# A change to a kernel

A Trainium2 kernel in raw Bass. Each change is traced through the code before it is run; then its result is given, and at the end why.

## The inputs

From the reference program:

~~~python
D_MODEL = 1024
BATCH = 1
SEQ = 256
DEPTH = 2
SSD_EXPAND = 2
SSD_INNER = SSD_EXPAND * D_MODEL
SSD_HEAD_DIM = 64
SSD_HEADS = SSD_INNER // SSD_HEAD_DIM
SSD_GROUPS = 4
SSD_STATE = 128
SSD_CONV = 5
SSD_CHUNK = 128
SSD_CONV_CH = SSD_INNER + 2 * SSD_GROUPS * SSD_STATE
DIFF_HEAD_DIM = 64
DIFF_HEADS = D_MODEL // (2 * DIFF_HEAD_DIM)
DIFF_WIDTH = DIFF_HEADS * 2 * DIFF_HEAD_DIM
Q_BLOCK = 128
ROPE_THETA = 10000.0
MEM_TOKENS = 256
CROSS_HEADS = 4
CROSS_HEAD_DIM = D_MODEL // CROSS_HEADS
CROSS_WIDTH = CROSS_HEADS * CROSS_HEAD_DIM
N_BRANCH = 3
IN_COLS = (SSD_INNER + SSD_CONV_CH + 2 * SSD_HEADS + 4 * DIFF_WIDTH
           + 2 * CROSS_WIDTH + N_BRANCH * D_MODEL)
DEEPNORM_ALPHA = (2 * DEPTH) ** 0.25
DEEPNORM_BETA = (8 * DEPTH) ** -0.25
NORM_EPS = 1e-5
N_META = 16
CONV_GROUPS = 8
CONV_GROUP_DIM = 64
D_CONV = CONV_GROUPS * CONV_GROUP_DIM
CONV_WIDTH = 3
MLA_HEADS = 8
QK_NOPE = 64
QK_ROPE = 32
V_HEAD = 64
Q_LORA = 256
KV_LORA = 128
NEG_INF = -1e30
def setup_inputs(seed=0):
    out = dict(first_inputs(seed))
    for name, value in second_inputs(seed + 1).items():
        if name != "x":
            out[name + "_2"] = value
    return out
def setup_inputs(seed=0):
    import zlib
    import numpy as np
    out = dict(_drawn_inputs(seed))
    spreads = {}
    factors = {'mem': 6.403,
     'conv_b': 8.0,
     'd_skip': 8.0,
     'ssd_norm_w': 8.0,
     'diff_lam': 8.0,
     'diff_norm_w': 8.0,
     'w_mem_kv': 6.037,
     'w_br_cross': 6.103,
     'gate_b': 8.0,
     'ln_g': 3.697,
     'ln_b': 3.611,
     'mix_b_gate_2': 8.0,
     'q_norm_g_2': 8.0,
     'kv_norm_g_2': 8.0}
    for name, (base, spread) in spreads.items():
        noise = np.random.default_rng([zlib.crc32(name.encode()), seed]).standard_normal(out[name].shape)
        drawn = base * np.exp(spread * noise) if base else spread * noise
        out[name] = __import__('jax').numpy.asarray(drawn.astype(out[name].dtype))
    for name, factor in factors.items():
        out[name] = (out[name] * factor).astype(out[name].dtype)
    return out
~~~

## The kernel

This version passes the check below. Parts that the changes do not touch are left out, as marked.

~~~python
import math
from contextlib import ExitStack
import concourse.bass as bass
from concourse import mybir
import numpy as np
F32 = mybir.dt.float32
F32R = mybir.dt.float32r
I32 = mybir.dt.int32
ACT = mybir.ActivationFunctionType
ALU = mybir.AluOpType
AXX = mybir.AxisListType.X
ds = bass.ds
P = 128
D = 1024
KT = D // P
DEPTH = 2
SEQ = 256
META = 16
TOK2 = META + SEQ
# ... lines 20 to 132 left out
def build(nc, a):
    ctx = ExitStack()
    with ctx:
# ... lines 136 to 146 left out
        xT = sb("xT", [P, KT, TOK2])
# ... lines 148 to 178 left out
        ps = [ctx.enter_context(nc.psum_tensor(f"ps{i}", [P, 512], F32)) for i in range(8)]
# ... lines 180 to 241 left out
        qk_raw, qk = cut(4, SEQ), cut(4, SEQ)
        rope_t = cut(2, SEQ)
        v_tok, mv_tok = cut(2, SEQ), cut(2, SEQ)
        cqk = cut(4, SEQ)
        dg, cg_t, cg_s = cut(2, SEQ), cut(2, SEQ), cut(2, SEQ)
        prob = [cut(2, SEQ) for _ in range(4)]
        p_mixT = [cut(2, SEQ) for _ in range(2)]
        pc, pcT = cut(2, SEQ), cut(2, SEQ)
        o_sq, o_rs, o_rs2, o_n = (p.rearrange("p a s -> p (a s)") for p in prob)
        cut = Cut(8192)
        part = cut(6, SEQ)
        m_sum = cut(2, SEQ)
        cut = Cut()
        part2, m_sum2 = cut(4, TOK2), cut(2, TOK2)
        cut = Cut()
        squares = cut(KT, TOK2)
        x_sum, off_sum, sq_sum = cut(2, TOK2), cut(1, TOK2)[:, 0, :], cut(2, TOK2)
        off2, rstd, rstd_in = cut(1, TOK2)[:, 0, :], cut(1, TOK2)[:, 0, :], cut(1, TOK2)[:, 0, :]
        ff_t, ff_g, ff_h = cut(2, TOK2), cut(2, TOK2), cut(2, TOK2)
        cut = Cut()
        b_in, c_in, cu = cut(4, TOK2), cut(4, TOK2), cut(4, TOK2 + 4)
        lat_raw, lat, lat_rs = cut(3, TOK2), cut(3, TOK2), cut(3, TOK2)
        kr_raw, kr_t, k_head = cut(1, TOK2)[:, 0, :], cut(2, TOK2), cut(2, TOK2)
        q_rot, q_head = cut(2, TOK2), cut(2, TOK2)
        v2_tok = cut(3, 2 * VH)
        s_m, s_m2 = cut(2, 3 * P), cut(2, TOK2)
        p_h, p_h2, pT = view(scratch, 0, 2, 3 * P), view(scratch, 4 * TOK2, 2, TOK2), view(scratch, 8 * TOK2, 2, 432)
        out_tok = view(big, 0, 2, D)
        ident_in = sem("ident_in")
        x_in = [sem(f"x_half_in{h}") for h in range(2)]
        mem_in = [sem(f"mem_half_in{h}") for h in range(2)]
        pos_in = sem("positions_in")
        tabs_in = sem("tabs_in")
        rows_in = sem("conv_rows_in")
        late_rows_in = sem("late_rows_in")
        w_dt_in = sem("w_dt_in")
        rot_in = [sem("q_rotated_in"), sem("k_rotated_in")]
        wr = [sem(f"weights_in{i}") for i in range(RAW + 1)]
        hi_ready = sem("weights_hi_ready")
        lo_ready = sem("weights_lo_ready")
        gd = sem("tile_done")
        gf = [sem(f"bank_free{i}") for i in range(2)]
        out_done = sem("out_done")
        params_in = sem("params_in")
        names = ("idle_ready skip_ready mem_turned mem_ready x_turned xT_ready rows_turned rows_free late_turned late_free dt_hi_ready dt_lo_ready x_hi_ready mem_hi_ready rope_ready x_ready dt_done dt_pre dt_exp a_ready row_done row_hi row_ready cum_ready sel_ready rows_cleared first_tap conv_acc "
                 "conv_tanh conv_ready xs_turned xdt_ready cb_done bc_done expo_ready decay_ready w_ready y_done "
                 "y_gated y_squared sq_added ssq_done ssd_sum ssd_rs ssd_ready "
# ... lines 289 to 295 stand in the diff
        S = {n: sem(n) for n in names.split()}
        block = ctx.enter_context(nc.Block())
        def rows(w):
            return w.rearrange("l (k p) c -> l p k c", p=P)
        W = {n: rows(a[n]) for n in ("w_in", "w_mem_kv", "w_br_ssd", "w_br_diff", "w_br_cross", "w_out",
                                     "ffn1_w_up_2", "ffn1_w_down_2", "ffn2_w_up_2", "ffn2_w_down_2", "mix_w_in_2", "w_uq_2",
                                     "w_ukv_2", "w_br_conv_2", "w_br_mla_2", "w_o_2")}
        def wcols(name, l, k0, nk, c, n):
            return W[name][ds(l, 1), :, k0:k0 + nk, ds(c, n)].rearrange("l p k c -> p (l k) c")
        @block.sync
        def _(sp):
            def const_cols(c, n, s):
                sp.dma_start(const[:, c:c + n], a["constants"][:, c:c + n]).then_inc(s, 16)
            def load(s, dst, src):
                sp.dma_start(dst, src).then_inc(s, 16)
            def spread(src):
                return src.unsqueeze(0).to_broadcast([P, src.shape[0]])
            const_cols(K_ID, P, ident_in)
            load(pos_in, pos_i, spread(a["positions"][0]))
            const_cols(K_INV, 5, pos_in)
            for src, dst, s in ((a["mem"][0], mem_tok, mem_in), (a["x"][0], x_tok, x_in)):
                for h in range(2):
                    c = slice(h * (D // 2), (h + 1) * (D // 2))
                    sp.dma_start(dst[:, :, c], src.rearrange("(t p) d -> p t d", p=P)[:, :, c]).then_inc(s[h], 16)
            def early_params():
                load(rows_in, rows_a[0:PA_ROWS, :, :], a["conv_w"].rearrange("l k (t p) -> (k t) l p", p=P))
                for at, src in ((PB_CONVB, a["conv_b"]), (PB_NORM, a["ssd_norm_w"]), (PB_LNG, a["ln_g"]),
                                (PB_LNB, a["ln_b"]), (PB_DNW, a["diff_norm_w"])):
                    n = src.shape[1] // P
                    load(rows_in, rows_b[at:at + n, :, :], src.rearrange("l (t p) -> t l p", p=P))
                load(rows_in, rows_b[PB_GATE:PB_GATE + 24, :, :], a["gate_b"].rearrange("l b (t p) -> (b t) l p", p=P))
            def late_params():
                const_cols(P, K_INV - P, tabs_in)
                const_cols(K_SUB, P, tabs_in)
                for l in range(DEPTH):
                    load(w_dt_in, w_dt[:, l, :, :], a["w_in"][l].rearrange("(k p) c -> p k c", p=P)[:, :, DT0:DT0 + 64])
                    if l == 0:
                        for dst, src in ((neg_a, a["a_log"]), (dt_bias, a["dt_bias"])):
                            load(params_in, dst.rearrange("p l n -> p (l n)"), spread(src.rearrange("l d h -> (l d h)")))
                        load(params_in, skip_all.rearrange("p l n -> p (l n)"), spread(a["d_skip"].rearrange("l h -> (l h)")))
                        load(params_in, lam_in.rearrange("p l n -> p (l n)"), spread(a["diff_lam"].rearrange("l a b -> (l a b)")))
                for at, src in ((PC_LNG, a["ln_g_2"]), (PC_LNB, a["ln_b_2"]), (PC_GATE, a["mix_b_gate_2"]),
                                (PC_CONV, a["conv_w_2"])):
                    n = src.shape[1] * src.shape[2] // P
                    load(late_rows_in, rows_c[at:at + n, :, :], src.rearrange("l b (t p) -> (b t) l p", p=P))
                for at, src in ((PC_QN, a["q_norm_g_2"]), (PC_KVN, a["kv_norm_g_2"])):
                    n = src.shape[1] // P
# ... lines 343 to 358 left out
            for l in range(DEPTH):
                L = l * L1_Q
                for g in range(GROUPS):
# ... lines 362 to 368 left out
                    if g == 0:
                        if l == 0:
                            sp.wait_ge(S["mem_ready"], 4)
                        else:
                            sp.wait_ge(S["merged_ready"], l * 4)
# ... lines 374 to 383 left out
                with sp.Fori(0, 4) as i:
                    Q = L + i * 2 + C_Q
                    cols(Q, 0, l, "w_br_ssd", i * 256)
                    cols(Q, 1, l, "w_br_ssd", i * 256, wk=KT)
                    cols(Q, 2, l, "w_br_diff", i * 256)
                    cols(Q, 3, l, "w_br_cross", i * 256)
                for u in range(4):
                    cols(L + D_Q, u, l, "w_out", u * 256)
            def feed_forward(l, Q, up, down):
                with sp.Fori(0, FT // 2) as i:
                    for u in range(2):
                        cols(Q + i, u, l, up, u * D_FF + i * 256)
                with sp.Fori(0, 2) as i:
                    for u in range(6):
                        cols(Q + i * 3 + DN_Q, u, l, down, (u // 3) * 256 + i * 512, (u % 3) * 8, DOWN_KT[u % 3])
            with sp.Fori(0, DEPTH) as l:
                L = l * L2_Q + BASE2_Q
                feed_forward(l, L, "ffn1_w_up_2", "ffn1_w_down_2")
                cols(L + M1_Q, 0, l, "mix_w_in_2", CQ2)
                halves(L + M1_Q, 1, l, "mix_w_in_2", CKV2, CKV2 + P - NOPE)
                for u in range(6):
                    cols(L + M1_Q, 2 + u, l, "mix_w_in_2", u * 256)
                with sp.Fori(0, 4) as i:
                    Q = L + i + M3_Q
                    cols(Q, 0, l, "mix_w_in_2", G2 + i * 512)
                    cols(Q, 1, l, "mix_w_in_2", G2 + 256 + i * 512)
                    sp.wait_ge(gd, l * (2 * L2_H) + i * 10 + (2 * (BASE2_H + M3_H) - 4))
                    for h in range(2):
                        for to, of, n in ((0, 0, QD), (QD, QD - ROPE // 2, ROPE // 2), (QD + ROPE // 2, NOPE, ROPE // 2)):
                            sp.dma_start(w_uq[:, :, h * P + to:h * P + to + n],
                                         wcols("w_uq_2", l, 0, 2, i * (2 * QD) + (h * QD + of), n)).then_inc(S["mla_weights"], 16)
                    sp.dma_start(w_ukv, wcols("w_ukv_2", l, 0, 1, i * 256, 256)).then_inc(S["mla_weights"], 16)
                with sp.Fori(0, 2) as i:
                    for u in range(2):
                        c = u * 256 + i * 512
                        unit(L + i + M4_Q, u, l, (0, 4, 0, 2 * P, "w_br_conv_2", 0, c), (4, 4, 0, 2 * P, "w_br_mla_2", 0, c))
                for u in range(4):
                    cols(L + M5_Q, u, l, "w_o_2", u * 256)
                feed_forward(l, L + F2_Q, "ffn2_w_up_2", "ffn2_w_down_2")
            sp.wait_ge(S["out_copied_act"], 1)
            sp.dma_start(a["out"][0, 0:P, 0:512], out_tok[:, 0, 0:512]).then_inc(out_done, 16)
            sp.wait_ge(S["out_copied_dve"], 1)
            sp.dma_start(a["out"][0, P:2 * P, 0:512], out_tok[:, 1, 0:512]).then_inc(out_done, 16)
            sp.wait_ge(S["out_copied_act"], 2)
            sp.dma_start(a["out"][0, 0:P, 512:D], out_tok[:, 0, 512:D]).then_inc(out_done, 16)
            sp.wait_ge(S["out_copied_dve"], 2)
            sp.dma_start(a["out"][0, P:2 * P, 512:D], out_tok[:, 1, 512:D]).then_inc(out_done, 16)
# ... lines 431 to 437 stand in the diff
                    x = xT[:, o, TOK2 - n:TOK2]
                    m = pool.tensor_tensor(x, x, norm_bias[:, o:o + 1].to_broadcast([P, n]), ALU.add)
                m.then_inc(S["x_full"], 1)
            pool.memset(idle, 0.0).then_inc(S["idle_ready"], 1)
            pool.wait_ge(params_in, 16 * 4)
            for l in range(DEPTH):
                for h in range(2):
                    pool.drain()
                    pool.tensor_copy(skip[h * 64:(h + 1) * 64, l, :],
                                     skip_all[h * 64:(h + 1) * 64, l, :].rearrange("p (t h) -> p h t", h=2)[:, h, :])
            pool.drain()
            pool.sem_inc(S["skip_ready"], 1)
            with pool.Fori(0, DEPTH) as l:
                pool.drain()
                pool.memset(cum_rows[2 * SSD_HEADS:P, :].bitcast(F32), 0.0).then_inc(S["rows_cleared"], 1)
                pool.drain()
                pool.memset(y_sum[:, :], 0.0)
                with pool.Fori(0, 4 * GROUPS // 2) as p:
                    for t in range(2):
                        pool.drain()
                        pool.wait_ge(S["y_squared"], l * 16 + p * 2 + t + 1)
                        pool.tensor_tensor(y_sum[:, :], y_sum[:, :], y_sq[:, t, :], ALU.add).then_inc(S["sq_added"], 1)
                add_bias(l, SEQ)
# ... lines 461 to 466 stand in the diff
            def bank(T, k):
                pe.wait_ge(gf[k % 2], T + k // 2 + 1)
            def tile(T, k, out, pairs):
                bank(T, k)
                n = len(pairs)
                for j, (w, x) in enumerate(pairs):
                    m = mm(out, w, x, start=(j == 0), stop=(j == n - 1))
                return m.then_inc(gd, 1)
            def read(T, k):
                pe.wait_ge(gf[k % 2], T + k // 2 + 2)
            def split(Q, p):
                pe.wait_ge(lo_ready, 4 * Q + p + 1 + LO_CREDIT)
            def passes(out, s, j, x, xj, first, last):
                wh, wl, xh, xl = w_hi[:, s, j, :], w_lo[:, s, j, :], x[0][:, xj, :], x[1][:, xj, :]
                mm(out, wh, xh, start=first, stop=False)
                mm(out, wh, xl, start=False, stop=False)
                return mm(out, wl, xh, start=False, stop=last)
            def proj(Q, T, k, p, x, n=SEQ, j0=0, nk=KT, own=None):
                if own is None:
                    bank(T, k)
                split(Q, p)
                out = (own or ps[k % 2])[:, 0:n]
                for j in range(j0, j0 + nk):
                    m = passes(out, p % PARTS, j, x, j, j == j0, j == j0 + nk - 1)
                return m.then_inc(gd, 1)
            x1 = (x_hi[:, :, META:TOK2], x_lo[:, :, META:TOK2])
            x2 = (x_hi, x_lo)
            mem = (mem_hi, mem_lo)
            y1, y2, hidden = (y_hi, y_lo), (y2_hi, y2_lo), (h_hi, h_lo)
            def first_three(Q, T, x, ready, n):
                for o in range(2):
                    bank(T, o)
                for o in range(3):
                    split(Q, o)
                outs = (ps[0][:, 0:n], ps[1][:, 0:n], ps[6][:, 0:n])
                for j in range(KT):
                    pe.wait_ge(S["x_hi_ready"], ready + j + 1)
                    for o, out in enumerate(outs):
                        mm(out, w_hi[:, o, j, :], x[0][:, j, :], start=(j == 0), stop=False)
                    for o, out in enumerate(outs):
                        mm(out, w_lo[:, o, j, :], x[0][:, j, :], start=False, stop=False)
                    pe.wait_ge(S["x_ready"], ready + j + 1)
                    for o, out in enumerate(outs):
                        m = mm(out, w_hi[:, o, j, :], x[1][:, j, :], start=False, stop=(j == KT - 1))
                        if j == KT - 1:
                            m.then_inc(gd, 1)
            def mean_tiles(NL, n):
                pe.wait_ge(S["x_summed"], NL + 1)
                mm(ps[2][:, 0:n], const[:, K_SUB:K_SUB + P], x_sum[:, 0, 0:n], start=True, stop=True).then_inc(S["mean_done"], 1)
            def off_first(NL, n):
                pe.wait_ge(S["off_summed"], NL + 1)
                mm(ps[4][:, 0:n], const[:, K_MEAN:K_MEAN + P], off_sum[:, 0:n], start=True, stop=False)
                quarter_sums(2, off_sum[:, 0:n], n, True, False)
# ... lines 520 to 526 left out
            def square_first(NL, n):
                pe.wait_ge(S["sq_summed"], NL + 1)
                quarter_sums(3, sq_sum[:, 0, 0:n], n, True, False)
            def off_part(T, o, n):
                read(T, o)
                quarter_sums(2, xT[:, o, TOK2 - n:TOK2], n, False, o == KT - 1, "off_rows_done")
                m = mm(ps[4][:, 0:n], const[:, K_MEAN:K_MEAN + P], xT[:, o, TOK2 - n:TOK2], start=False, stop=(o == KT - 1))
                if o == KT - 1:
                    m.then_inc(S["off_done"], 1)
            def square_part(NL, o, n):
                pe.wait_ge(S["sq_ready"], NL * 6 + o - 1)
                quarter_sums(3, squares[:, o, 0:n], n, False, o == KT - 1, "var_done")
# ... lines 539 to 541 left out
            def last_sums(T, NL, n):
# ... lines 543 to 547 left out
                pe.wait_ge(S["rstd_made"], NL + 1)
                q = n // 4
                for g in range(4):
                    mm(ps[2][:, g * q:(g + 1) * q], const[:, K_ID + 32 * g:K_ID + 32 * g + 1].to_broadcast([P, P]), rstd[:, 0:q],
                       start=True, stop=True).then_inc(S["rstd_spread"], 1)
# ... lines 553 to 606 left out
            for l in range(DEPTH):
# ... lines 608 to 777 left out
                with pe.Fori(0, 4) as i:
                    Q, T = L + i * 2 + C_Q, LH + i * 3 + C_H
                    for u in range(2):
                        for o in range(2):
# ... lines 782 to 784 left out
                            for j in range(KT):
                                if j % 4 == 0:
                                    pe.wait_ge(S["y_split"], l * 8 + (2 * u + j // 4 + 1))
                                m = passes(ps[o][:, 0:SEQ], 2 * u + o, j, y1, KT * u + j, u + j == 0, u == 1 and j == KT - 1)
                            m.then_inc(gd if u else S["branch_part"], 1)
                    for b in (2, 3):
                        for o in range(2):
                            bank(T, 2 * b - 2 + o)
                            split(Q, 2 * b + o)
                            for j in range(KT):
                                if o == 0 and j % 4 == 0:
                                    pe.wait_ge(S["y_split"], l * 8 + (2 * b + j // 4 + 1))
                                m = passes(ps[o][:, 0:SEQ], (2 * b + o) % PARTS, j, y1, KT * b + j, j == 0, j == KT - 1)
                            m.then_inc(gd, 1)
                def project_out(Q, T, NL, x, n, merged, other_bank=0, heads=2):
                    pe.wait_ge(S["merged_ready"], merged + 3)
# ... lines 801 to 807 left out
                    pe.wait_ge(S["merged_ready"], merged + 4)
# ... lines 809 to 917 left out
                        else:
                            read(T, k - 4)
                        if i == 0 and k == 2:
                            pe.wait_ge(S["mla_ready"], l * 4 + 5)
                        proj(Q, T, k, p, [y[:, :, TOK2 - size:TOK2] for y in y2], size, 4 * b, 4, own=m4_bank[k % 4])
                project_out(L + M5_Q, LH + M5_H, NL + 1, x_kept, size, l * 4 + 4 * DEPTH, 1)
                feed_forward(l * 2 + 1, L + F2_Q, LH + F2_H, NL + 2, x_kept, size)
            for j in range(KT):
                pe.wait_ge(S["x_out"], j + 1)
                for t in range(2):
                    m = pe.transpose(out_bank[2 * (j // 4) + t][:, j % 4 * P:(j % 4 + 1) * P], xT[:, j, META + t * P:META + (t + 1) * P], ident)
                    if j % 4 == 3:
                        m.then_inc(S["out_turned"], 1)
        @block.scalar
        def _(act):
            def fn(out, in_, f, **kw):
                return act.activation(out, in_, f, **kw)
            def copy(out, in_, scale=1.0):
                return act.activation(out, in_, ACT.Copy, scale=scale)
            def done(T, k):
                act.wait_ge(gd, T * 2 + k + 1)
            turned_layers = 0
            def split(Q, p):
                slot = slot_of(Q, p)
                if p % 2 == 0:
                    if turning(Q, p):
                        act.wait_ge(wr[slot], RAW_COUNT[2 * Q + p // 2] * UNIT_INC)
                    else:
                        act.wait_ge(wr[slot], (Q + p // PARTS) * UNIT_INC + (1 - RAW_LESS * turned_layers) * UNIT_INC)
                copy(w_hi[:, p % PARTS, :, :], raw_at(slot)[:, :, (p % 2) * P:(p % 2 + 1) * P]).then_inc(hi_ready, 1)
            def split_after(Q, T, k, p):
                done(T, k)
                split(Q, p)
            def root_table():
                fn(stats[:, 56:57], const[:, K_ONES:K_ONES + 1], ACT.Sqrt)
            def first_squares(NL, b_col, params, n):
                copy(norm_bias[:, :], params[:, ds(b_col, KT)]).then_inc(S["bias_ready"], 1)
                c = slice(TOK2 - n, TOK2)
                for h in range(2):
                    act.wait_ge(S["centred"], NL * 2 + h + 1)
                    t = slice(2 * h, 2 * h + 2)
                    fn(squares[:, t, 0:n], xT[:, t, c], ACT.Square).then_inc(S["sq_ready"], 1)
            def square(T, o, n):
                act.wait_ge(gf[o % 2], T + o // 2 + 2)
                fn(squares[:, o, 0:n], xT[:, o, TOK2 - n:TOK2], ACT.Square).then_inc(S["sq_ready"], 1)
            def layer_norm(NL, eps, n, last_split, final=False):
                c = slice(TOK2 - n, TOK2)
# ... lines 965 to 970 stand in the diff
                    return
                last_split()
                for o in range(KT):
                    act.wait_ge(S["ln_scaled"], NL * KT + o + 1)
                    fn(x_hi[:, o, c], xT[:, o, c], ACT.Identity, bias=norm_bias[:, o:o + 1]).then_inc(S["x_hi_ready"], 1)
            taps, pb_, pc_ = [t[:, :, :].rearrange("p l n -> p (l n)") for t in (pa_all, pb_all, pc_all)]
            def pair(bank):
                return bank[:, :].rearrange("p (f s) -> p f s", f=2)
            for b in range(4):
                act.wait_ge(S["mem_turned"], b + 1)
                copy(mem_hi[:, 2 * b:2 * b + 2, :], pair(mem_banks[b])).then_inc(S["mem_hi_ready"], 1)
            act.wait_ge(S["angles_ready"], 1)
            fn(sinT[:, :], red[:, 0, :], ACT.Sin, scale=const[:, K_SIGN:K_SIGN + 1])
            fn(cosT[:, :], red[:, 1, :], ACT.Sin).then_inc(S["rope_ready"], 1)
            def x_first(b):
                act.wait_ge(S["x_turned"], b + 1)
                copy(x_hi[:, 2 * b:2 * b + 2, META:TOK2], pair(x_banks[b])).then_inc(S["x_hi_ready"], 2)
            for b in range(4):
                x_first(b)
            for p in range(PARTS):
                split(0, p)
            act.wait_ge(S["rows_turned"], 1)
            at = 0
            for dst, pieces in ((pa_all, ((0, PA_ROWS, 0.5),)),
                                (pb_all, ((PB_CONVB, PB_NORM, 0.5), (PB_NORM, PB_GATE, 1.0), (PB_GATE, PB_LNG, 0.5), (PB_LNG, PB_ROWS, 1.0)))):
                n = dst.shape[2]
                for lo, hi, s in pieces:
                    m = copy(dst[:, :, lo:hi], ps[5][:, at:at + DEPTH * n].rearrange("p (l n) -> p l n", l=DEPTH)[:, :, lo:hi], s)
                at += DEPTH * n
            m.then_inc(S["rows_free"], 1)
            act.wait_ge(tabs_in, 32)
            def dt_weights(l):
                act.wait_ge(w_dt_in, 16 * DEPTH)
                copy(w_dt_hi[:, l, :, :], w_dt[:, l, :, :]).then_inc(S["dt_hi_ready"], 1)
            def small_params():
                act.wait_ge(params_in, 16 * 4)
                fn(neg_a[:, :, :], neg_a[:, :, :], ACT.Exp).then_inc(S["nega_exp"], 1)
                copy(head_sel[2 * SSD_HEADS:P, :], const[2 * SSD_HEADS:P, K_ID:K_ID + SSD_HEADS])
                for r in (0, SSD_HEADS):
                    m = copy(head_sel[r:r + SSD_HEADS, :], const[r:r + SSD_HEADS, K_ID + r:K_ID + r + SSD_HEADS])
                m.then_inc(S["sel_ready"], 1)
                act.wait_ge(S["lam_dot"], 1)
                fn(stats[:, 4:8], stats[:, 0:4], ACT.Exp).then_inc(S["lam_exp"], 1)
            def x_copy(b):
                act.wait_ge(S["x_ready"], KT)
                copy(xT[:, 2 * b:2 * b + 2, META:TOK2], pair(x_banks[b])).then_inc(S["xT_ready"], 1)
            def late_copies():
                act.wait_ge(S["late_turned"], 1)
                for lo, hi, s in ((0, PC_GATE, 1.0), (PC_GATE, PC_CONV, 0.5), (PC_CONV, PC_ROWS, 1.0)):
                    copy(pc_all[:, :, lo:hi], ps[4][:, 0:DEPTH * PC_ROWS].rearrange("p (l n) -> p l n", l=DEPTH)[:, :, lo:hi], s)
                meta = ps[4][:, SEQ:SEQ + KT * META].rearrange("p (f s) -> p f s", f=KT)
                copy(xT[:, :, 0:META], meta)
                copy(x_hi[:, :, 0:META], meta).then_inc(S["late_free"], 1)
# ... lines 1024 to 1026 left out
            for l in range(DEPTH):
                L, LH = l * L1_Q, l * L1_H + SETUP_H
                turned_layers = l + 1
                for g in range(GROUPS):
# ... lines 1031 to 1037 left out
                    copy(conv_in[:, :, 0:2], zeros)
                    copy(conv_in[:, :, 2 + SEQ:4 + SEQ], zeros)
                    for j in range(6):
                        done(T, j)
                        bank = {2: ps[6], 3: ps[5]}.get(j, ps[j % 2]) if g == 0 else ps[j % 2]
                        copy(conv_in[:, j, 2:2 + SEQ], bank[:, 0:SEQ]).then_inc(gf[j % 2], 1)
# ... lines 1044 to 1060 left out
                    def z_tile(j):
                        done(T, 6 + j)
                        copy(z_silu[:, j, :], ps[j % 2][:, 0:SEQ])
# ... lines 1064 to 1073 left out
                    if g == 0:
                        act.wait_ge(S["row_done"], l + 1)
                        copy(cum_rows[0:SSD_HEADS, :], ps[3][0:SSD_HEADS, :]).then_inc(S["row_hi"], 1)
                        copy(cum_tok[:, :, :].rearrange("p t h -> p (t h)"), ps[2][:, 0:2 * 64]).then_inc(S["cum_ready"], 1)
# ... lines 1078 to 1115 left out
                def y_first(c):
                    copy(y_hi[:, 4 * c:4 * c + 4, :], y_all[:, 4 * c:4 * c + 4, :]).then_inc(S["y_hi_ready"], 1)
                for i in range(4):
                    Q, T, N = L + i * 4 + B_Q, LH + i * 8 + B_H, l * 4 + i
                    def evac(k, out, scale=1.0):
                        done(T, k)
                        copy(out, ps[k % 2][:, 0:SEQ], scale).then_inc(gf[k % 2], 1)
# ... lines 1123 to 1154 left out
                    if i == 0:
                        act.wait_ge(S["ssq_done"], l + 1)
                        copy(rs_ssd[:, 0, :], ps[7][:, 0:SEQ]).then_inc(S["ssd_sum"], 1)
# ... lines 1158 to 1168 left out
                    for h in range(2):
                        act.wait_ge(S["mix_turned"], N * 2 + h + 1)
                        copy(p_mixT[h].rearrange("p a b -> p (a b)"), ps[6 + h][:, :]).then_inc(S["mixT_ready"], 1)
# ... lines 1172 to 1186 left out
                    copy(pcT.rearrange("p a b -> p (a b)"), ps[5][:, :]).then_inc(S["cT_ready"], 1)
# ... lines 1188 to 1201 left out
                for i in range(4):
                    Q, T = L + i * 2 + C_Q, LH + i * 3 + C_H
                    for o in range(2):
                        act.wait_ge(S["branch_part"], l * 8 + i * 2 + (o + 1))
# ... lines 1206 to 1213 left out
                    act.wait_ge(S["merged_sum"], l * 4 + i + 1)
                    copy(x_hi[:, ds(i * 2, 2), META:TOK2], m_sum).then_inc(S["merged_hi"], 1)
# ... lines 1216 to 1225 left out
            def feed_forward(f, Q, T, NL, b_col, size, final=False):
                def hidden_hi(i, j):
                    act.wait_ge(gf[j], T + i * 2 + 3)
                    copy(h_hi[:, ds(i * 2 + j, 1), 0:size].rearrange("p a s -> p (a s)"), ff_h[:, j, 0:size]).then_inc(S["h_hi_ready"], 1)
# ... lines 1230 to 1263 left out
            for l in range(DEPTH):
# ... lines 1265 to 1268 left out
                def evac(T, k, out, scale=1.0, m=P, bank=None):
                    done(T, k)
                    copy(out, (bank or ps[k % 2])[0:m, 0:TOK2], scale).then_inc(gf[k % 2], 1)
# ... lines 1272 to 1289 left out
                for i in range(4):
# ... lines 1291 to 1295 left out
                    for h in range(2):
                        done(T, h)
                        copy(q_head[0:QD, h, :], ps[h][0:QD, 0:TOK2], MLA_SCALE)
                        copy(q_rot[NOPE:QD, h, :], ps[h][QD:P, 0:TOK2], MLA_SCALE).then_inc(gf[h], 1)
# ... lines 1300 to 1302 left out
                    copy(v2_tok[:, 0, :], ps[0][:, 0:2 * VH]).then_inc(gf[0], 1)
                    done(T, 5)
                    copy(v2_tok[:, 1, :], ps[1][:, 0:2 * VH])
                    copy(v2_tok[0:META, 2, :], ps[1][0:META, 2 * VH:4 * VH]).then_inc(gf[1], 1)
# ... lines 1307 to 1316 left out
                    for h in range(2):
                        gate(2 + h)
                        act.wait_ge(S["p2_turned"], N * 2 + h + 1)
                        copy(pT[:, h, 0:2 * TOK2 - P], ps[6 + h][:, 0:2 * TOK2 - P])
                        copy(pT[0:META, h, 2 * TOK2 - P:2 * TOK2 - P + META],
# ... lines 1322 to 1324 left out
                    if i < 3:
                        t = (slice(0, 1), slice(1, 2), slice(2, 4))[i]
                        copy(y2_hi[:, t, :], y_conv[:, t, :])
                    split(Q, 6)
                    act.wait_ge(S["pv2_done"], N + 1)
                    copy(y2_hi[:, ds(i + 4, 1), :].rearrange("p a s -> p (a s)"), ps[2][:, 0:TOK2]).then_inc(S["mla_hi"], 1)
                    split(Q, 7)
                for q in range(4):
# ... lines 1333 to 1335 left out
                    act.wait_ge(S["merged_sum"], l * 4 + q + (4 * DEPTH + 1))
                    copy(x_hi[:, 2 * q:2 * q + 2, TOK2 - size:TOK2], m_sum2[:, :, 0:size]).then_inc(S["merged_hi"], 1)
# ... lines 1338 to 1348 left out
            def out_copy(k):
                act.wait_ge(S["out_turned"], k + 1)
                copy(out_tok[:, k % 2, (k // 2) * 512:(k // 2 + 1) * 512], out_bank[k][:, :]).then_inc(S["out_copied_act"], 1)
            for o in range(KT):
                act.wait_ge(S["ln_scaled"], (4 * DEPTH - 1) * KT + o + 1)
                fn(xT[:, o, META:TOK2], xT[:, o, META:TOK2], ACT.Identity, bias=norm_bias[:, o:o + 1]).then_inc(S["x_out"], 1)
# ... lines 1355 to 1357 left out
        def _(v):
# ... lines 1359 to 1368 left out
            def wide(x, n):
                return x.unsqueeze(1).to_broadcast([x.shape[0], n, x.shape[1]])
            def split(Q, p):
                v.wait_ge(hi_ready, 4 * Q + p + 1)
                tt(w_lo[:, p % PARTS, :, :], raw_at(slot_of(Q, p))[:, :, (p % 2) * P:(p % 2 + 1) * P], wh_f[:, p % PARTS, :, :],
                   ALU.subtract).then_inc(lo_ready, 1)
# ... lines 1375 to 1398 left out
            for b in range(4):
                v.wait_ge(S["mem_hi_ready"], b + 1)
                t = slice(2 * b, 2 * b + 2)
                tt(mem_lo[:, t, :], pair(mem_banks[b]), mem_hi[:, t, :].bitcast(F32), ALU.subtract).then_inc(S["mem_ready"], 1)
            def x_rest(b):
                v.wait_ge(S["x_hi_ready"], 2 * b + 2)
                t = slice(2 * b, 2 * b + 2)
                tt(x_lo[:, t, META:TOK2], pair(x_banks[b]), xh_f[:, t, META:TOK2], ALU.subtract).then_inc(S["x_ready"], 2)
            for b in range(4):
                x_rest(b)
            v.sem_inc(S["x_full"], 1)
            for p in range(PARTS):
                split(0, p)
            def dt_weights(l):
                v.wait_ge(S["dt_hi_ready"], l + 1)
                tt(w_dt_lo[:, l, :, :], w_dt[:, l, :, :], w_dt_hi[:, l, :, :].bitcast(F32), ALU.subtract).then_inc(S["dt_lo_ready"], 1)
# ... lines 1415 to 1420 left out
            def lam_factors():
                v.wait_ge(S["lam_exp"], 1)
                for l in range(DEPTH):
                    ts(lam[:, l, 2:3], stats[:, 5 + 2 * l:6 + 2 * l], -LAMBDA_INIT[l], None, ALU.add)
                    v.memset(lam[:, l, 1:2], 0.5 * (1.0 - LAMBDA_INIT[l]))
                v.drain()
                for l in range(DEPTH):
                    tt(lam[:, l, 0:1], lam[:, l, 2:3], stats[:, 4 + 2 * l:5 + 2 * l], ALU.subtract)
            def meta_rest():
                v.wait_ge(S["late_free"], 1)
                tt(x_lo[:, :, 0:META], xT[:, :, 0:META], xh_f[:, :, 0:META], ALU.subtract)
            dt_weights(0)
            lam_products()
            def sum_tile(T, NL, o, scale, n, third=None):
                if o == 0:
                    v.wait_ge(S["x_full"], NL + 1)
                done(T, o)
                c, p = slice(TOK2 - n, TOK2), (third if third and o == 2 else ps[o % 2])[:, 0:n]
                if o < SUB:
                    stt(xT[:, o, c], xT[:, o, c], scale, p, ALU.mult, ALU.add).then_inc(gf[o % 2], 1)
                else:
                    tt(xT[:, o, c], xT[:, o, c], p, ALU.add).then_inc(gf[o % 2], 1)
            def sum_first(NL, n):
                c = slice(TOK2 - n, TOK2)
                v.drain()
                tt(x_sum[:, :, 0:n], xT[:, 0:2, c], xT[:, 2:4, c], ALU.add)
                v.drain()
                tt(x_sum[:, 0, 0:n], x_sum[:, 0, 0:n], x_sum[:, 1, 0:n], ALU.add).then_inc(S["x_summed"], 1)
            def centre(NL, scale, n):
                c = slice(TOK2 - n, TOK2)
                v.wait_ge(S["mean_done"], NL + 1)
                t = xT[:, SUB:KT, c]
                stt(t, t, scale, wide(ps[2][:, 0:n], KT - SUB), ALU.mult, ALU.subtract)
                for h in range(2):
                    t = xT[:, 2 * h:2 * h + 2, c]
                    tt(t, t, wide(ps[2][:, 0:n], 2), ALU.subtract).then_inc(S["centred"], 1)
                v.drain()
            def sum_squares(NL, n):
                c = slice(TOK2 - n, TOK2)
                v.drain()
                tt(off_sum[:, 0:n], xT[:, 4, c], xT[:, 5, c], ALU.add).then_inc(S["off_summed"], 1)
                v.wait_ge(S["sq_ready"], NL * 6 + 2)
                tt(sq_sum[:, :, 0:n], squares[:, 0:2, 0:n], squares[:, 2:4, 0:n], ALU.add)
                v.drain()
                v.wait_ge(S["sq_ready"], NL * 6 + 4)
                tt(sq_sum[:, :, 0:n], sq_sum[:, :, 0:n], squares[:, 4:6, 0:n], ALU.add)
                v.drain()
                tt(sq_sum[:, 0, 0:n], sq_sum[:, 0, 0:n], sq_sum[:, 1, 0:n], ALU.add).then_inc(S["sq_summed"], 1)
# ... lines 1469 to 1478 stand in the diff
                    v.wait_ge(S["x_hi_ready"], NL * KT + KT + o + 1)
                    stt(x_lo[:, o, c], xT[:, o, c], params[:, ds(b_col + o, 1)], xh_f[:, o, c], ALU.add,
                        ALU.subtract).then_inc(S["x_ready"], 1)
                v.wait_ge(S["off_squared"], NL + 1)
# ... lines 1483 to 1523 stand in the diff
            v.wait_ge(tabs_in, 32)
            for l in range(DEPTH):
                L, LH = l * L1_Q, l * L1_H + SETUP_H
                def dt_exponent():
                    bias_l = flat(dt_bias[:, ds(l, 1), :])
                    for t in range(2):
                        v.wait_ge(S["dt_done"], l * 2 + t + 1)
                        tt(dt_x[:, 0, t * 64:(t + 1) * 64], ps[2 + t][:, 0:64], bias_l, ALU.add)
                    v.drain()
                    stt(dt_x[:, 1, :], dt_x[:, 0, :], -1.0, dt_x[:, 0, :], ALU.mult, ALU.min).then_inc(S["dt_pre"], 1)
                def dt_softplus():
                    nega_l = flat(neg_a[:, ds(l, 1), :])
                    if l == 0:
                        v.wait_ge(S["nega_exp"], 1)
                        ts(neg_a[:, :, :], neg_a[:, :, :], -1.0, None, ALU.mult)
                    v.wait_ge(S["dt_exp"], l + 1)
                    u, s, s2, p_ = dt_x[:, 2, :], dt_x[:, 4, :], dt_x[:, 5, :], dt_x[:, 6, :]
                    ts(dt_x[:, 3, :], u, 2.0, None, ALU.add)
                    v.drain()
                    v.reciprocal(dt_x[:, 3, :], dt_x[:, 3, :])
                    v.drain()
                    tt(s, u, dt_x[:, 3, :], ALU.mult)
                    v.drain()
                    tt(s2, s, s, ALU.mult)
                    v.drain()
                    ts(p_, s2, 1.0 / 17, None, ALU.mult)
                    for c in (15, 13, 11, 9, 7, 5, 3):
                        v.drain()
                        stt(p_, p_, 1.0 / c, s2, ALU.add, ALU.mult)
                    v.drain()
                    stt(p_, p_, 1.0, s, ALU.add, ALU.mult)
                    ts(dt_x[:, 7, :], dt_x[:, 0, :], 0.0, None, ALU.max)
                    v.drain()
                    stt(flat(dt_tok[:, :, :]), p_, 2.0, dt_x[:, 7, :], ALU.mult, ALU.add)
                    v.drain()
                    for t in range(2):
                        m = tt(a_tok[:, t, :], dt_tok[:, t, :], nega_l, ALU.mult)
                    m.then_inc(S["a_ready"], 1)
                for g in range(GROUPS):
                    Q, T, G = L + g * 4 + A_Q, LH + g * 8 + A_H, l * GROUPS + g
                    def conv(j):
                        first = g * 4 + j if j < 4 else g + 16 + 4 * (j - 4)
                        v.wait_ge(S["first_tap"], G * 6 + j + 1)
                        c = xbc[:, j, :]
                        tap = lambda n: taps[:, ds(l * PA_ROWS + first + n * CONV_TILES, 1)]
                        for n in range(1, CONV_TAPS):
                            if n > 1:
# ... lines 1571 to 1592 left out
                    if g == 0:
                        v.wait_ge(S["row_hi"], l + 1)
                        tt(cum_rows[SSD_HEADS:2 * SSD_HEADS, :], ps[3][0:SSD_HEADS, :], cum_rows[0:SSD_HEADS, :].bitcast(F32),
                           ALU.subtract).then_inc(S["row_ready"], 1)
# ... lines 1597 to 1641 left out
                def y_rest(c):
                    v.wait_ge(S["y_hi_ready"], l * 8 + c + 1)
                    t = slice(4 * c, 4 * c + 4)
                    tt(y_lo[:, t, :], y_all[:, t, :], y_hi[:, t, :].bitcast(F32), ALU.subtract).then_inc(S["y_split"], 1)
# ... lines 1646 to 1648 left out
                for i in range(4):
# ... lines 1650 to 1652 left out
                    for pair_ in range(2):
# ... lines 1654 to 1657 left out
                        tt(rope_t, qk_raw[:, t, :], wide(cosT[:, :], 2), ALU.mult)
                        v.wait_ge(rot_in[pair_], (N + 1) * 4 * 16)
                        tt(qk[:, t, :], qk[:, t, :], wide(sinT[:, :], 2), ALU.mult)
# ... lines 1661 to 1734 left out
                for i in range(4):
# ... lines 1736 to 1753 left out
                    tt(m_sum, part[:, 0:2, :], part[:, 4:6, :], ALU.add).then_inc(S["merged_sum"], 1)
                    v.drain()
                    v.wait_ge(S["merged_hi"], l * 4 + i + 1)
                    tt(x_lo[:, ds(i * 2, 2), META:TOK2], m_sum, xh_f[:, ds(i * 2, 2), META:TOK2], ALU.subtract).then_inc(S["merged_ready"], 1)
# ... lines 1758 to 1768 left out
            def feed_forward(f, Q, T, NL, g_col, b_col, size, final=False):
# ... lines 1770 to 1775 left out
                def hidden_lo(i, j):
                    v.wait_ge(S["h_hi_ready"], f * FT + i * 2 + j + 1)
                    tt(flat(h_lo[:, ds(i * 2 + j, 1), 0:size]), ff_h[:, j, 0:size], flat(hh_f[:, ds(i * 2 + j, 1), 0:size]),
                       ALU.subtract).then_inc(S["h_ready"], 1)
# ... lines 1780 to 1814 left out
            for l in range(DEPTH):
# ... lines 1816 to 1863 left out
                for i in range(4):
# ... lines 1865 to 1867 left out
                    tt(q_rot[rot, :, :], q_rot[rot, :, :], wide(const[rot, K_SIN2:K_SIN2 + TOK2], 2), ALU.mult)
                    tt(q_head[rot, :, :], q_head[rot, :, :], wide(const[rot, K_COS2:K_COS2 + TOK2], 2), ALU.mult)
# ... lines 1870 to 1894 left out
                    if i < 3:
                        t = (slice(0, 1), slice(1, 2), slice(2, 4))[i]
                        tt(y2_lo[:, t, :], y_conv[:, t, :], conv_f[:, t, :], ALU.subtract)
                    tt(flat(y2_lo[:, ds(i + 4, 1), :]), ps[2][:, 0:TOK2], flat(mla_f[:, ds(i, 1), :]), ALU.subtract).then_inc(S["mla_ready"], 1)
                    split(Q, 7)
                def merged_rest(q):
                    t = slice(2 * q, 2 * q + 2)
                    v.wait_ge(S["merged_hi"], l * 4 + q + (4 * DEPTH + 1))
                    c = slice(TOK2 - size, TOK2)
                    tt(x_lo[:, t, c], m_sum2[:, :, 0:size], xh_f[:, t, c], ALU.subtract).then_inc(S["merged_ready"], 1)
                for q in range(4):
# ... lines 1906 to 1917 left out
                    tt(m_sum2[:, :, 0:size], part2[:, 0:2, 0:size], part2[:, 2:4, 0:size], ALU.add).then_inc(S["merged_sum"], 1)
# ... lines 1919 to 1955 left out
~~~

## The check

Each version is built for the chip and then run in the instruction-level simulator with its race detector on. The run must end, and the outputs must be finite and agree with the reference within bounds. A version can fail by a data race, a semaphore race, a deadlock, NaN or inf, wrong values, a read of memory that it has not written, or a refusal by the build. The simulator fills memory that was never written with NaN and refuses most reads of bytes that still belong to an earlier tile. The race detector takes semaphore waits and drains, with what follows from them, as order. Queue order serves between TensorE's matmuls and transposes, except in the row-tile case below; on another engine it does not order a compute instruction's write after an earlier compute instruction's read, whatever the distance. It also counts as data races, when nothing orders them, two engines on one PSUM bank and 32-partition quadrant, reads included; two matmuls from different row tiles of one tiling mode into one bank and quadrant; and two Pool instructions in which different Q7 cores both read or both write the same 16 partitions, the cores being counted from each operand's start partition. A wait on an engine's compute instruction covers its earlier compute instructions. Most reads of SBUF or PSUM bytes last written under another tensor's name are refused, padding included.

## Change 1, to the kernel above

~~~diff
--- before.py
+++ after.py
@@ -289,7 +289,7 @@
                  "qk_ready s_done s_max p_ready mix_ready mix_turned mixT_ready pv_done o_squared osum_done "
                  "o_var o_rsq att_ready dg_tanh cg_tanh cs_done cs_max cp_ready cn_ready "
                  "cturned cT_ready cpv_done cross_ready "
-                 "y_hi_ready y_split branch_part merged_sum merged_hi merged_ready mean_done centred x_summed off_summed sq_summed sq_ready off_done off_rows_done off_squared var_done var_ready rstd_ready rstd_made rstd_spread ln_scaled bias_ready x_full "
+                 "y_hi_ready y_split branch_part merged_sum merged_hi merged_ready mean_done centred x_summed off_summed sq_summed sq_ready off_done off_rows_done off_copied less_off off_squared var_done var_ready rstd_ready rstd_made rstd_spread ln_scaled bias_ready x_full "
                  "ff_tanh h_hi_ready h_ready down_part mla_weights conv2_made mla_hi lat_squared lsum_done lvar_ready lrs_ready lat_ready "
                  "krot_done kr_ready q_ready s2_done s2_masked s2_max "
                  "lam_dot lam_exp nega_exp angles_ready p2_ready p2_norm p2_turned p2T_ready pv2_done mla_ready x_out out_turned out_copied_act out_copied_dve")
@@ -431,7 +431,13 @@
             sp.wait_ge(out_done, 64)
         @block.gpsimd
         def _(pool):
+            def less_offset(NL, n):
+                pool.wait_ge(S["off_copied"], NL + 1)
+                for o in range(2, KT):
+                    x = xT[:, o, TOK2 - n:TOK2]
+                    pool.tensor_tensor(x, x, off_sum[:, 0:n], ALU.subtract).then_inc(S["less_off"], 1)
             def add_bias(NL, n):
+                less_offset(NL, n)
                 pool.wait_ge(S["bias_ready"], NL + 1)
                 pool.wait_ge(S["x_ready"], NL * KT + KT + KT)
                 for o in range(KT):
@@ -461,6 +467,7 @@
             with pool.Fori(0, 3 * DEPTH - 2) as n:
                 add_bias(n + DEPTH, TOK2)
             add_bias(4 * DEPTH - 2, SEQ)
+            less_offset(4 * DEPTH - 1, SEQ)
         @block.tensor
         def _(pe):
             mm = pe.matmul
@@ -965,6 +972,8 @@
                 q = n // 4
                 act.wait_ge(S["off_rows_done"], 4 * (NL + 1))
                 fn(off2[:, 0:q], ps[2][:, 0:q], ACT.Square).then_inc(S["off_squared"], 1)
+                act.wait_ge(S["off_done"], NL + 1)
+                copy(off_sum[:, 0:n], ps[4][:, 0:n]).then_inc(S["off_copied"], 1)
                 act.wait_ge(S["var_ready"], NL + 1)
                 fn(rstd_in[:, 0:q], rstd[:, 0:q], ACT.Sqrt, bias=const[:, K_EPS + eps:K_EPS + eps + 1]).then_inc(S["rstd_ready"], 1)
                 if final:
@@ -1469,10 +1478,11 @@
             def layer_norm(NL, g_col, b_col, params, n, last_split, final=False):
                 c = slice(TOK2 - n, TOK2)
                 q = n // 4
-                def less_offset(o, k=2):
-                    t = xT[:, o:o + k, c]
-                    tt(t, t, wide(ps[4][:, 0:n], k), ALU.subtract)
+                def less_offset(o):
+                    tt(xT[:, o, c], xT[:, o, c], ps[4][:, 0:n], ALU.subtract)
                 def scaled(o):
+                    if o >= 2:
+                        v.wait_ge(S["less_off"], NL * 6 + o - 1)
                     stt(xT[:, o, c], xT[:, o, c], params[:, ds(g_col + o, 1)], ps[2][:, 0:n], ALU.mult,
                         ALU.mult).then_inc(S["ln_scaled"], 1)
                 def lower(o):
@@ -1483,41 +1493,21 @@
                 v.wait_ge(S["var_done"], 4 * (NL + 1))
                 tt(rstd[:, 0:q], ps[3][:, 0:q], off2[:, 0:q], ALU.subtract).then_inc(S["var_ready"], 1)
                 v.wait_ge(S["off_done"], NL + 1)
-                less_offset(0, 1)
+                less_offset(0)
                 v.wait_ge(S["rstd_ready"], NL + 1)
                 v.reciprocal(rstd[:, 0:q], rstd_in[:, 0:q]).then_inc(S["rstd_made"], 1)
-                less_offset(1, 1)
+                less_offset(1)
                 v.drain()
                 v.wait_ge(S["rstd_spread"], 4 * (NL + 1))
                 if final:
-                    scaled(0)
-                    less_offset(2)
-                    v.drain()
-                    for o in range(1, 4):
-                        scaled(o)
-                    less_offset(4)
-                    less_offset(6)
-                    v.drain()
-                    for o in range(4, KT):
+                    for o in range(KT):
                         scaled(o)
                     return
                 scaled(0)
-                less_offset(2)
                 scaled(1)
-                lower(0)
-                lower(1)
-                scaled(2)
-                less_offset(4)
-                scaled(3)
-                lower(2)
-                lower(3)
-                scaled(4)
-                less_offset(6)
-                scaled(5)
-                lower(4)
-                lower(5)
-                scaled(6)
-                scaled(7)
+                for o in range(2, KT):
+                    lower(o - 2)
+                    scaled(o)
                 lower(6)
                 lower(7)
                 last_split()
~~~

### Trace

1. The hunks, in order.
- Hunk 1 adds two semaphores, `off_copied` and `less_off`.
- Hunk 2 adds a Pool `less_offset(NL, n)`. It waits `off_copied >= NL + 1`, subtracts `off_sum[:, 0:n]` in place from `xT[:, o, TOK2-n:TOK2]` for o = 2..7, and increments `less_off` each time. It is called at the head of `add_bias`.
- Hunk 3 adds a last Pool call, `less_offset(7, SEQ)`.
- Hunk 4 makes ScalarE wait `off_done >= NL + 1`, copy `ps[4][:, 0:n]` into `off_sum[:, 0:n]`, and increment `off_copied`.
- Hunk 5 makes VectorE `less_offset` one tile wide, and `scaled(o)` waits `less_off >= NL*6 + o - 1` for o >= 2.
- Hunk 6 keeps VectorE's `less_offset(0)` and `less_offset(1)`, removes those of tiles 2..7 with two drains of the final branch, and reorders `lower` and `scaled`.

2. Semaphore space and operands. The Trainium skill ("Trainium Architecture — The Big Picture") gives 256 hardware semaphores per core. The name list holds about 125 entries and roughly 25 more are declared separately, so two more likely fit in the 256 on the core, of which some are reserved. Pool's operands `xT` and `off_sum` are in SBUF, all 128 partitions, fp32. ScalarE reads PSUM and writes SBUF. These operands are legal for their engines. Each Q7 core stays on its own 16 partitions, because both operands start at partition 0.

3. Counts of `off_copied` and `less_off`. There are 8 layer norms, NL = 0..7.
- Pool calls `add_bias(l, SEQ)` for NL 0 and 1, `add_bias(n + 2, TOK2)` for n = 0..3 (NL 2..5), `add_bias(6, SEQ)`, and `less_offset(7, SEQ)`. That makes 8 calls with 6 increments each, 48 in all.
- The ScalarE copy stands before `if final:`, so it runs 8 times and `off_copied` reaches 8.
- For NL 0, `scaled(2)` waits 1 and `scaled(7)` waits 6. For NL 3, `scaled(2)` waits 19, which is 18 + 1. For NL 7, `scaled(7)` waits 48.
- Each wait names the increment of tile o in norm NL, and only one engine increments, so the counts agree.

4. Is there a wait cycle? TensorE raises `off_done` in `off_part(T, 7, n)`, after `read(T, 7)`, which needs only VectorE's `sum_tile`. ScalarE then copies, and this needs nothing from Pool. Pool subtracts and then waits `bias_ready` and `x_ready >= NL*8 + 16`. VectorE's `scaled(2..7)` need `less_off`, which Pool raises before that `x_ready` wait. `lower(o - 2)` waits `x_hi_ready`, which ScalarE raises after `ln_scaled` of tile o - 2, already issued. At NL 0 and 1 Pool has first to finish the `y_squared` loop of that layer, which precedes the norm. No cycle forms.

5. The new write of `off_sum`. Its earlier writer is VectorE in `sum_squares`, and its earlier readers are TensorE's `off_first` matmuls behind `off_summed`. ScalarE writes it after `off_done`, which a later TensorE matmul of the same norm raises. A wait on an engine's compute instruction covers its earlier compute instructions, so both the earlier write and the earlier reads are ordered before the copy. Pool reads after `off_copied`, and the same columns `0:n` are written by the copy under the same name. The next VectorE write of `off_sum` comes after `scaled(7)`, which waited for Pool's last read. This access is closed by `act.wait_ge(S["off_done"], NL + 1)` and the `less_off` waits.

6. Pool's writes of `xT` tiles 2..7. The earlier accessors in the norm include VectorE's `sum_tile`, `sum_first`, `centre` and `sum_squares`, TensorE's `off_part`, and ScalarE's squares.
- ScalarE's `square` calls come before the copy on ScalarE, if the left-out caller issues them before `layer_norm`. The wait on `off_copied` then covers them. The caller's lines are left out.
- TensorE's reads of tiles 6 and 7 are covered through `off_done`. That matmul follows `read(T, 7)` on `gf`, which covers VectorE's earlier writes.
- `add_bias` writes the same tiles later, after `x_ready`, which follows `scaled` and so follows `less_off`.

On the printed lines these writes are ordered.

7. The new read of PSUM bank `ps[4]`. There are now two engines reading it in each norm.
- ScalarE: `act.wait_ge(S["off_done"], NL + 1)`, then `copy(off_sum[:, 0:n], ps[4][:, 0:n])`.
- VectorE: `v.wait_ge(S["off_done"], NL + 1)`, then `less_offset(0)`, which is `tt(xT[:, 0, c], xT[:, 0, c], ps[4][:, 0:n], ALU.subtract)`.

Both read all 128 partitions, so they share all four quadrants of the bank. The question is whether anything orders the copy against `less_offset(0)`.

8. Is the copy ordered before `less_offset(0)`? VectorE's waits ahead of it at NL 0 are `off_squared >= 1`, `var_done >= 4` and `off_done >= 1`.
- `off_squared` is raised by `fn(off2[:, 0:q], ps[2][:, 0:q], ACT.Square)`, which ScalarE issues before the copy, so it does not cover the copy.
- `var_done` and `off_done` come from TensorE matmuls that wait on `sq_ready`, `sq_summed`, `off_summed` and `gf`. All of these are raised before the copy.
- `off_copied` is awaited only by Pool.

Nothing that VectorE has waited on follows the copy.

9. Is `less_offset(0)` ordered before the copy? ScalarE's waits ahead of the copy are `off_rows_done` and `off_done`, both raised by TensorE before VectorE reaches `less_offset(0)`. That instruction carries no increment. The next VectorE increment is `rstd_made`, which depends on `rstd_ready` from the Sqrt, and ScalarE issues the Sqrt after the copy. The `var_ready` wait also stands after the copy, and its increment precedes `less_offset(0)`. Neither direction has an edge. The Trainium skill ("PSUM — Partial Sum Buffer") states that two engines on one bank and quadrant at once collide even when both only read, ScalarE against VectorE included. The check counts this pair as a data race. In the earlier version VectorE alone read `ps[4]` during the norm, so the pair is new. It arises at NL 0 with columns 0:256 and repeats in every norm, with columns 0:272 at NL 2..5.

10. The second VectorE read, `less_offset(1)`, follows `v.wait_ge(S["rstd_ready"], NL + 1)`. The Sqrt that raises it comes after the copy on ScalarE, so that wait covers the copy, and this read is ordered.

11. The removed code. The dropped `less_offset` calls carried no semaphore waits. The two dropped drains separated VectorE's subtraction from `scaled` of tiles 2..7, and the `less_off` waits now take that role. The drain after `less_offset(1)` remains for tiles 0 and 1. `lower(o)` reads tile o after `x_hi_ready`, which follows `ln_scaled` of that tile. The values are unchanged, since `off_sum` is an fp32 copy of `ps[4]`.

12. Weighing. The build should accept the operands and the semaphores, the counts match, and no deadlock appears. The one fault is the unordered pair on bank `ps[4]`: ScalarE's new copy and VectorE's `less_offset(0)`, both released by `off_done` alone. The missing order holds on every schedule and is met in the first layer norm. The run is expected to stop there with a data race of the PSUM bank kind.

Verdict before the run: it fails with a data race (chance of passing: 4 in 100).

### Result

The version failed with a data race.

~~~text
PsumBankConflict: PSUM bank conflict (core 0): DVE READ(ps4) and the earlier Activation READ(ps4) both use PSUM bank 4, partitions 0-31, and nothing orders them: the earlier instruction is Activation instruction #697 and engine DVE is only synchronized with Activation instructions through #696.
Prior Instruction I-17223 : ACT Activation wait:S[off_done]>=1 out=[dt.float32@scratch_set+2720:[[10368, 128], [1, 256]]] in=[dt.float32@ps4_set:[[512, 128], [1, 256]], 0, 1, 0] func=ActivationFunctionType.Copy  update:S[off_copied]++1
Current Instruction I-21112 : DVE TensorTensor wait:S[off_done]>=1 out=[dt.float32@xT_set+16:[[2176, 128], [1, 256]]] in=[dt.float32@xT_set+16:[[2176, 128], [1, 256]], dt.float32@ps4_set:[[512, 128], [1, 256]]] op=AluOpType.subtract 
~~~

## Trying a fix

Step 9 found this fault: Activation #697 is the `off_copied` copy from `ps4`, unordered against DVE's `less_offset(0)`. The message's #696 fits `off_squared`, already awaited. VectorE must wait for `off_copied`, whose copy already follows `off_done`; delaying the copy instead would delay Pool.

~~~diff
--- before.py
+++ after.py
@@ -1493,5 +1493,5 @@
                 v.wait_ge(S["var_done"], 4 * (NL + 1))
                 tt(rstd[:, 0:q], ps[3][:, 0:q], off2[:, 0:q], ALU.subtract).then_inc(S["var_ready"], 1)
-                v.wait_ge(S["off_done"], NL + 1)
+                v.wait_ge(S["off_copied"], NL + 1)
                 less_offset(0)
                 v.wait_ge(S["rstd_ready"], NL + 1)
~~~

The copy increments `off_copied` once per norm, so NL + 1 names the right one, and the wait also implies `off_done`. VectorE raises `var_ready` before it, and the copy needs only TensorE, so no cycle forms. TensorE's later writes of `ps[4]` that follow VectorE now follow the copy too. The remaining risk is Pool's new accesses to `xT` and to `off_sum` in the shared scratch, which rest partly on left-out lines. Chance of passing: 85 in 100.

The patched version passed the check.

The run confirms that awaiting `off_copied` closes the race and that nothing behind it fails, though the patched version was not run on a chip. The patch cures the fault: the two reads of `ps[4]` are now in order, and `less_offset(1)` was already ordered by `rstd_ready`. It gives up only their overlap, which the bank rule forbids. No part of the change is undone, and no other place shows the slip.

## Why change 1 failed

The rule is that two engines may not use one PSUM bank and quadrant at once, read against read included. The check counts such an unordered pair as a race, and the Trainium skill ("PSUM — Partial Sum Buffer") states the collision. Before the change, VectorE alone read this bank during the norm.

On a chip the kernel would go wrong when the two reads overlap (not run): the same skill page reports `PSUM_COLLISION`, status 1004, and mostly wrong data for colliding readers.

The trace in hindsight. The forecast before the first run was right, and steps 7 to 9 decided it. Step 6 rested on left-out callers for ScalarE's squares, step 8 on the partly left-out TensorE waits behind `var_done`, and step 2 on a rough semaphore count: the name list is printed in full, but `RAW`, which sizes `wr`, is not. The build settles the count. The patched version keeps the Pool writes, the `less_off` waits and the new order of `lower` and `scaled`, and its pass bears out steps 3 to 6 and 11 in the simulator only.

To carry over. When a change adds an access to a PSUM bank, read or write, list the accesses of every other engine to that bank and quadrant, and check for each pair that one access comes after a wait, direct or through other engines' waits, on an increment raised by the other access, by a later compute instruction of its engine, or behind a later drain of that engine. A shared wait on the TensorE producer orders neither reader against the other.
